# A change to a kernel

A Trainium2 kernel in Tile. Each change is traced through the code before it is run; then its result is given, and at the end why.

## The inputs

From the reference program:

~~~python
D_MODEL = 1024
BATCH = 1
SEQ = 256
DEPTH = 2
D_FF = 2816
CONV_K = 4
SSM_EXPAND = 2
SSM_INNER = SSM_EXPAND * D_MODEL
SSM_HEAD_DIM = 64
SSM_HEADS = SSM_INNER // SSM_HEAD_DIM
SSM_GROUPS = 4
SSM_STATE = 128
SSM_CONV_DIM = SSM_INNER + 2 * SSM_GROUPS * SSM_STATE
SSM_CHUNK = 128
DN_HEADS = 8
DN_HEAD_K = 128
DN_HEAD_V = 128
DN_K_DIM = DN_HEADS * DN_HEAD_K
DN_V_DIM = DN_HEADS * DN_HEAD_V
DN_CONV_DIM = 2 * DN_K_DIM + DN_V_DIM
DN_CHUNK = 64
IN_SPLIT_SIZES = (SSM_INNER, SSM_CONV_DIM, SSM_HEADS,
                  DN_CONV_DIM, DN_V_DIM, DN_HEADS, DN_HEADS,
                  D_MODEL, D_MODEL)
IN_DIM = sum(IN_SPLIT_SIZES)
EPS = 1e-6
kernel_name = "hybrid_ssd_gdn_macaron_trunk"
_drawn_inputs = setup_inputs
def setup_inputs(seed: int = 0) -> dict:
    key = jax.random.key(seed)
    k = jax.random.split(key, 23)
    f32 = jnp.float32
    def dense(kk, shape, fan_in):
        return jax.random.normal(kk, shape, f32) * fan_in ** -0.5
    def gain(kk, shape):
        return 1.0 + 0.02 * jax.random.normal(kk, shape, f32)
    def dt_bias(kk, shape):
        u = jax.random.uniform(kk, shape, f32)
        dt = jnp.exp(u * (math.log(0.1) - math.log(1e-3)) + math.log(1e-3))
        return dt + jnp.log(-jnp.expm1(-dt))
    def a_log(kk, shape):
        return jnp.log(jax.random.uniform(kk, shape, f32, 1.0, 16.0))
    L = DEPTH
    return {
        "x": jax.random.normal(k[0], (BATCH, SEQ, D_MODEL), f32),
        "ffn1_norm": gain(k[1], (L, D_MODEL)),
        "ffn1_w_in": dense(k[2], (L, D_MODEL, 2 * D_FF), D_MODEL),
        "ffn1_w_out": dense(k[3], (L, D_FF, D_MODEL), D_FF),
        "mix_norm": gain(k[4], (L, D_MODEL)),
        "w_in": dense(k[5], (L, D_MODEL, IN_DIM), D_MODEL),
        "ssm_conv_w": dense(k[6], (L, CONV_K, SSM_CONV_DIM), CONV_K),
        "ssm_conv_b": 0.02 * jax.random.normal(k[7], (L, SSM_CONV_DIM), f32),
        "ssm_dt_bias": dt_bias(k[8], (L, SSM_HEADS)),
        "ssm_a_log": a_log(k[9], (L, SSM_HEADS)),
        "ssm_d": 1.0 + 0.1 * jax.random.normal(k[10], (L, SSM_HEADS), f32),
        "ssm_norm": gain(k[11], (L, SSM_INNER)),
        "ssm_w_branch": dense(k[12], (L, SSM_INNER, D_MODEL), SSM_INNER),
        "dn_conv_w": dense(k[13], (L, CONV_K, DN_CONV_DIM), CONV_K),
        "dn_dt_bias": dt_bias(k[14], (L, DN_HEADS)),
        "dn_a_log": a_log(k[15], (L, DN_HEADS)),
        "dn_norm": gain(k[16], (L, DN_HEAD_V)),
        "dn_w_branch": dense(k[17], (L, DN_V_DIM, D_MODEL), DN_V_DIM),
        "w_out": dense(k[18], (L, D_MODEL, D_MODEL), D_MODEL),
        "ffn2_norm": gain(k[19], (L, D_MODEL)),
        "ffn2_w_in": dense(k[20], (L, D_MODEL, 2 * D_FF), D_MODEL),
        "ffn2_w_out": dense(k[21], (L, D_FF, D_MODEL), D_FF),
        "final_norm": gain(k[22], (D_MODEL,)),
    }
def setup_inputs(seed=0):
    import zlib
    import numpy as np
    out = dict(_drawn_inputs(seed))
    spreads = {}
    factors = {'ffn1_norm': 3.879,
     'ssm_conv_b': 2.948,
     'ssm_norm': 17.561,
     'dn_norm': 29.208,
     'ffn2_norm': 5.748,
     'final_norm': 7.957}
    for name, (base, spread) in spreads.items():
        noise = np.random.default_rng([zlib.crc32(name.encode()), seed]).standard_normal(out[name].shape)
        drawn = base * np.exp(spread * noise) if base else spread * noise
        out[name] = __import__('jax').numpy.asarray(drawn.astype(out[name].dtype))
    for name, factor in factors.items():
        out[name] = (out[name] * factor).astype(out[name].dtype)
    return out
~~~

## The kernel

This version passes the check below. Parts that the changes do not touch are left out, as marked.

~~~python
from contextlib import ExitStack
import concourse.bass as bass
import concourse.tile as tile
from concourse import mybir
from concourse._compat import with_exitstack
F32 = mybir.dt.float32
F32R = mybir.dt.float32r
I32 = mybir.dt.int32
AF = mybir.ActivationFunctionType
ALU = mybir.AluOpType
AX = mybir.AxisListType
PSUM = bass.MemoryType.PSUM
DRAM = bass.MemoryType.DRAM
P = 128
D = 1024
S = 256
DEPTH = 2
FF = 2816
EPS = 1e-6
KT = D // P
FC = FF // 256
HS = 32
GS = 4
HD = 8
UNITS = 126
LPW = 48 * 5 + 16 + 1
RPW = 112
CW = 8 * P + 2
PRI = 400
NRAW = 5
NSPL = 5
@with_exitstack
def trunk_kernel(ctx, tc, x, wst, wsm, norms, lpar, rpar, cst, out):
    nc = tc.nc
    V, A, G, PE = nc.vector, nc.scalar, nc.gpsimd, nc.tensor
    cpool = ctx.enter_context(tc.tile_pool(name="cpool", bufs=1))
    wpool = ctx.enter_context(tc.tile_pool(name="wpool", bufs=1))
    slots = ctx.enter_context(tc.tile_pool(name="slots", bufs=1))
    s2 = ctx.enter_context(tc.tile_pool(name="s2", bufs=9))
    sm = ctx.enter_context(tc.tile_pool(name="sm", bufs=1))
    accp = ctx.enter_context(tc.tile_pool(name="accp", bufs=4, space=PSUM))
    trp = ctx.enter_context(tc.tile_pool(name="trp", bufs=4, space=PSUM))
    dram = ctx.enter_context(tc.tile_pool(name="dram", bufs=2, space=DRAM))
    def act(o, i, func=AF.Copy, **kw):
        return A.activation(out=o, in_=i, func=func, **kw)
    def tt(o, a, b, op):
        return V.tensor_tensor(out=o, in0=a, in1=b, op=op)
    def stt(o, a, s, b, op0, op1):
        return V.scalar_tensor_tensor(out=o, in0=a, scalar=s, in1=b, op0=op0, op1=op1)
    def ts(o, a, s1, op0, sc2=None, op1=None):
        if op1 is None:
            return V.tensor_scalar(out=o, in0=a, scalar1=s1, scalar2=None, op0=op0)
        return V.tensor_scalar(out=o, in0=a, scalar1=s1, scalar2=sc2, op0=op0, op1=op1)
    def f(ap):
        return ap.bitcast(F32)
    def tmp2(name):
        return s2.tile([P, 512], F32, tag="s2", name=name)
    def trb(name):
        return trp.tile([P, 512], F32, tag="tr", name=name)
    def accb(name):
        return accp.tile([P, 512], F32, tag="acc", name=name)
    def small(shape, name, bufs=2):
        return sm.tile(shape, F32, tag=name, name=name, bufs=bufs)
# ... lines 64 to 66 left out
    def load(j):
        r = wpool.tile([P, 1024], F32, tag="wraw", name="wraw", bufs=NRAW)
        state["last"] = nc.sync.dma_start(r[:], wst[j // 2, :, (j % 2) * 1024 : (j % 2 + 1) * 1024])
        raws[j] = r
    def prep(j):
        r = raws.pop(j)
        hi = wpool.tile([P, 1024], F32R, tag="whi", name="whi", bufs=NSPL)
        lo = wpool.tile([P, 1024], F32R, tag="wlo", name="wlo", bufs=NSPL)
        act(hi[:], r[:])
        tt(lo[:], r[:], f(hi[:]), ALU.subtract)
        halves[j] = (hi, lo)
    def ahead(key, n, fn):
        while state[key] < min(n, n_halves):
            fn(state[key])
            state[key] += 1
    def take():
        j = state["taken"]
        state["taken"] = j + 1
        ahead("loaded", j + NSPL + NRAW - 1, load)
        ahead("prepped", j + 1 if state["hold"] else j + NSPL, prep)
        return halves.pop(j)
    def rsqrt(o, v, shape):
        G.tensor_tensor(out=o, in0=v, in1=mhalf[:, 0:1].to_broadcast(shape), op=ALU.pow)
    def norm_vec(i):
        nw = cpool.tile([P, D], F32, tag="nw", name="nw")
        d = lambda: nc.sync.dma_start(nw[:], norms[i].partition_broadcast(P))
        if state["last"] is None:
            d()
        else:
            with tc.issue_after(state["last"].ins):
                d()
        return nw
    h = cpool.tile([P, 2, D], F32, name="h")
    cs = cpool.tile([P, CW], F32, name="cs")
# ... lines 101 to 110 left out
    ident = cs[:, 0:P]
    U = cs[:, P : 2 * P]
    UU = cs[:, P : 3 * P]
    LIMN = cs[:, 3 * P : 4 * P]
    LIMT = cs[:, 4 * P : 5 * P]
    SEL = [cs[:, 5 * P : 6 * P], cs[:, 6 * P : 7 * P]]
    LAST = cs[:, 7 * P : 8 * P]
    ones = cs[:, 8 * P : 8 * P + 1]
    mhalf = cpool.tile([P, 1], F32, name="mhalf")
    V.memset(mhalf[:], -0.5)
    Y = [cpool.tile([P, 512], F32, name=f"Y{i}") for i in range(2)]
    for y in Y:
        G.memset(y[:], 0.0)
    uTh = cpool.tile([P, KT, S], F32R, name="uTh")
    uTl = cpool.tile([P, KT, S], F32R, name="uTl")
    def rstd_of(t):
        ss = small([P, 2], "ss")
        for n in range(2):
            junk = tmp2("junk")
            act(junk[:], h[:, t, n * 512 : (n + 1) * 512], AF.Square, scale=1.0 / 32.0, accum_out=ss[:, n : n + 1])
        z = small([P, 2], "zz")
        ts(z[:, 0:1], ss[:, 0:1], ss[:, 1:2], ALU.add, EPS, ALU.add)
        rsqrt(z[:, 1:2], z[:, 0:1], [P, 1])
        return z[:, 1:2]
    def rms_chain(t, nw):
        r = rstd_of(t)
        hns = []
        for n in range(2):
            hn = tmp2("hn")
            ins = stt(hn[:], h[:, t, n * 512 : (n + 1) * 512], r, nw[:, n * 512 : (n + 1) * 512], ALU.mult, ALU.mult)
            hns.append(hn)
        for n in range(2):
            bank = trb("hnT")
            for k in range(4):
                PE.transpose(bank[:, k * P : (k + 1) * P], hns[n][:, k * P : (k + 1) * P], ident)
            oh = uTh[:, 4 * n : 4 * n + 4, t * P : (t + 1) * P]
            ol = uTl[:, 4 * n : 4 * n + 4, t * P : (t + 1) * P]
            bv = bank[:].rearrange("p (k t) -> p k t", k=4)
            act(oh, bv)
            tt(ol, bv, f(oh), ALU.subtract)
        return ins
    def norm_in(nw, add=None):
        for t in range(2):
            with tc.high_priority(offset=PRI):
                if add:
                    add(t)
                ins = rms_chain(t, nw)
            if t == 0:
                state["hold"] = False
                with tc.issue_after(ins.ins):
                    ahead("prepped", state["taken"] + 2, prep)
    def mm3(ps, lh, ll, rh, rl, start, stop):
        PE.matmul(ps, lh, rh, start=start, stop=False)
        PE.matmul(ps, lh, rl, start=False, stop=False)
        PE.matmul(ps, ll, rh, start=False, stop=stop)
    def mm3w(ps, wh, wl, mh, ml, start, stop):
        PE.matmul(ps, wh, mh, start=start, stop=False)
        PE.matmul(ps, wh, ml, start=False, stop=False)
        PE.matmul(ps, wl, mh, start=False, stop=stop)
    def tok_chunk(ps, first=False):
        groups = [[0, 1, 2, 3]] if first else [[0, 1], [2, 3]]
        for grp in groups:
            ws = [(q, take()) for q in grp]
            for t in range(2):
                for q, (wh, wl) in ws:
                    for k in range(2):
                        kt = 2 * q + k
                        mm3(
                            ps[t][:],
                            uTh[:, kt, t * P : (t + 1) * P],
                            uTl[:, kt, t * P : (t + 1) * P],
                            wh[:, k * 512 : (k + 1) * 512],
                            wl[:, k * 512 : (k + 1) * 512],
                            kt == 0,
                            kt == KT - 1,
                        )
    def chan_chunk(ps):
        ws = [take(), take()]
        for a in range(2):
            for q in range(2):
                wh, wl = ws[q]
                for k in range(4):
                    kt = 4 * q + k
                    c0 = k * 256 + a * P
                    mm3w(
                        ps[:, a * 256 : (a + 1) * 256],
                        wh[:, c0 : c0 + P],
                        wl[:, c0 : c0 + P],
                        uTh[:, kt, :],
                        uTl[:, kt, :],
                        kt == 0,
                        kt == KT - 1,
                    )
    def out_chunks(ps, stat, ks, last, group=1):
        for g0 in range(0, len(ks), group):
            kk = ks[g0 : g0 + group]
            ws = [(k, take()) for k in kk]
            for t in range(2):
                order = [(k, n) for n in range(2) for k in range(len(kk))]
                if t == 1:
                    order = [(k, n) for k in range(len(kk)) for n in range(2)]
                for k, n in order:
                    k, (wh, wl) = ws[k]
                    sh, sl = stat(k, t)
                    mm3(
                        ps[t][n][:], sh, sl,
                        wh[:, n * 512 : (n + 1) * 512], wl[:, n * 512 : (n + 1) * 512],
                        k == 0, k == last,
                    )
    def close(po, stat, n_k, nw):
        out_chunks(po, stat, list(range(n_k - NSPL)), n_k - 1)
        state["hold"] = True
        out_chunks(po, stat, list(range(n_k - NSPL, n_k)), n_k - 1, group=NSPL)
        def add(t):
            for n in range(2):
                hv = h[:, t, n * 512 : (n + 1) * 512]
                stt(hv, po[t][n][:], 0.5, hv, ALU.mult, ALU.add)
        if nw is None:
            return add
        norm_in(nw, add)
    def ffn(nxt):
        gh = [slots.tile([P, 8, S], F32R, tag=t_, name="gh") for t_ in ("sA", "sB", "sC")]
        gl = [slots.tile([P, 8, S], F32R, tag=t_, name="gl") for t_ in ("sD", "sE", "sF")]
        def split(k0, bv):
            oh = gh[k0 // 8][:, k0 % 8 : k0 % 8 + 2, :]
            ol = gl[k0 // 8][:, k0 % 8 : k0 % 8 + 2, :]
            act(oh, bv)
            tt(ol, bv, f(oh), ALU.subtract)
        ps = [accb("f0"), accb("f1")]
        tok_chunk(ps, first=True)
# ... lines 241 to 246 left out
        for c in range(FC - 1):
            g2 = tmp2("g2")
            for a in range(2):
                pc = accb("fc")
                chan_chunk(pc)
                sg = s2.tile([P, S], F32, tag="ca", name="sg", bufs=2)
# ... lines 253 to 261 left out
        po = [[accb("o"), accb("o")] for _ in range(2)]
        def stat(k, t):
            return (gh[k // 8][:, k % 8, t * P : (t + 1) * P], gl[k // 8][:, k % 8, t * P : (t + 1) * P])
        return close(po, stat, 22, nxt)
    def mixer(l, nxt):
        with tc.issue_after(state["last"].ins):
            lp = cpool.tile([P, LPW], F32, tag="lp", name="lp")
            nc.sync.dma_start(lp[:], lpar[l])
            rp = cpool.tile([P, RPW], F32, tag="rp", name="rp")
            nc.sync.dma_start(rp[:], rpar[l].partition_broadcast(P))
            wsr = s2.tile([P, KT, 48], F32, tag="s2", name="wsr")
            nc.sync.dma_start(wsr[:], wsm[l])
        wsh = cpool.tile([P, KT, 48], F32R, tag="wsh", name="wsh")
        wsl = cpool.tile([P, KT, 48], F32R, tag="wsl", name="wsl")
# ... lines 276 to 281 left out
        yz = [slots.tile([P, 2, 512], F32, tag=f"y{g}", name="yz") for g in range(GS)]
        def z_unit(g, first=False):
            ps = [accb("z0"), accb("z1")]
            tok_chunk(ps, first=first)
            for t in range(2):
                act(yz[g][:, t, :], ps[t][:], AF.Silu)
        def conv(ps, ti, dest, bias):
            cp = lp[:, 5 * ti : 5 * ti + 5]
            ca = s2.tile([P, S], F32, tag="ca", name="ca", bufs=2)
            if bias:
                act(ca[:], ps, AF.Identity, scale=cp[:, 3:4], bias=cp[:, 4:5])
            else:
                act(ca[:], ps, AF.Copy, scale=cp[:, 3:4])
            for j in range(1, 4):
                stt(ca[:, j:], ps[:, : S - j], cp[:, 3 - j : 4 - j], ca[:, j:], ALU.mult, ALU.add)
            act(dest, ca[:].rearrange("p (c i) -> p c i", c=4), AF.Silu)
        z_unit(0, first=True)
# ... lines 299 to 303 left out
        rows = sm.tile([40, 2, P], F32, tag="rows", name="rows", bufs=1)
        rdram = dram.tile([40, S], F32, tag="rdram", name="rdram")
        gbt = []
        def scalars():
# ... lines 308 to 310 left out
            smT = s2.tile([48, S], F32, tag="s2", name="smT")
# ... lines 312 to 316 left out
            scr = s2.tile([P, 5, 2, 40], F32, tag="s2", name="scr")
            xb, ax, z, s_, q_ = (scr[:, i] for i in range(5))
            tt(xb, pv[:, :, 0:40], rp[:, None, 0:40].to_broadcast([P, 2, 40]), ALU.add)
            act(dq[:, :, 8:16], pv[:, :, 40:48], AF.Tanh, scale=0.5)
            ts(dq[:, :, 8:16], dq[:, :, 8:16], 0.5, ALU.mult, 0.5, ALU.add)
            ea = small([P, 40], "ea", 1)
            act(ea[:], alog, AF.Exp)
            stt(ax, xb, -1.0, xb, ALU.mult, ALU.max)
            act(z, ax, AF.Exp, scale=-1.0)
            ts(s_, z, 2.0, ALU.add)
            V.reciprocal(out=s_, in_=s_)
            tt(s_, s_, z, ALU.mult)
            tt(q_, s_, s_, ALU.mult)
            ts(z, q_, 1.0 / 15.0, ALU.mult)
            for d_ in (13.0, 11.0, 9.0, 7.0, 5.0, 3.0):
                stt(z, z, 1.0 / d_, q_, ALU.add, ALU.mult)
            stt(z, z, 1.0, s_, ALU.add, ALU.mult)
            ts(ax, xb, 0.0, ALU.max)
            stt(sp[:], z, 2.0, ax, ALU.mult, ALU.add)
            stt(la[:], sp[:], -1.0, ea[:, None, :].to_broadcast([P, 2, 40]), ALU.mult, ALU.mult)
            yield
            psr = trb("psr")
            for t in range(2):
                PE.matmul(psr[0:40, t * 256 : (t + 1) * 256], la[:, t, :], UU, start=True, stop=True)
            pr = psr[:].rearrange("p (t c) -> p t c", t=2)
            V.tensor_copy(rows[0:32], pr[0:32, :, 0:P])
# ... lines 343 to 345 left out
            for t in range(2):
                PE.transpose(pac[:, t * 40 : (t + 1) * 40], rows[:, t, :], ident[0:40, 0:40])
            V.tensor_copy(ac[:], pac[:, 0:80].rearrange("p (t c) -> p t c", t=2))
            V.tensor_copy(dq[:, :, 0:8], ac[:, :, 32:40])
            yield
            psp = trb("psp")
            for c in range(4):
                PE.matmul(psp[:, c * 16 : (c + 1) * 16], SEL[c % 2], dq[:, c // 2, :], start=True, stop=True)
            for a in range(2):
                V.tensor_copy(
# ... lines 356 to 360 left out
        kP = slots.tile([P, 4, 4, 2, 64], F32, tag="sA", name="kP")
        qP = slots.tile([P, 4, 4, 2, 64], F32, tag="sB", name="qP")
        Q = slots.tile([P, 16, P], F32, tag="sC", name="Q")
        AT = slots.tile([P, 16, P], F32, tag="sD", name="AT")
        T = slots.tile([P, 16, P], F32, tag="sE", name="T")
        TT = slots.tile([P, 16, P], F32, tag="sF", name="TT")
        kd = slots.tile([P, 3, 4, P], F32, tag="sG", name="kd")
        vb = slots.tile([P, 4, 4, P], F32, tag="sH", name="vb")
        eA = small([P, 32], "eA", 1)
        dE = small([P, 32], "dE", 1)
        gl2 = small([P, 4, 4], "gl2", 1)
        dec = small([P, 4, 4], "dec", 1)
        egl = small([P, 8, 4], "egl", 1)
        eG = small([P, 4, 4], "eG", 1)
        c2 = small([P, 4, 4], "c2", 1)
        c3n = small([P, 4, 4], "c3n", 1)
        kq = small([P, 2, 4, 4], "kq", 1)
        oe = small([P, 4, 4], "oe", 1)
        def masks():
            for hp in range(4):
                gb = s2.tile([P, 2, 4, 64], F32, tag="s2", name="gb")
                nc.sync.dma_start(
                    gb[:].rearrange("p a c i -> p (a c i)"),
                    rdram[32 + 2 * hp : 34 + 2 * hp].rearrange("a b -> (a b)").partition_broadcast(P),
                )
                gbt.append(gb)
            for hp in range(4):
                gv = gbt[hp][:].rearrange("p a c i -> p c a i")
                for c in range(4):
                    ts(AT[:, 4 * hp + c].rearrange("p (a i) -> p a i", a=2), gv[:, c], Gp[:, hp, c : c + 1], ALU.subtract)
                for a in range(2):
                    V.tensor_copy(egl[:, 2 * hp + a, :], gbt[hp][:, a, :, 63])
                    tt(gl2[64 * a : 64 * a + 64, hp], gbt[hp][64 * a : 64 * a + 64, a, :, 63], Gp[64 * a : 64 * a + 64, hp], ALU.subtract)
            for hp in range(0, 4, 2):
                dT = AT[:, 4 * hp : 4 * hp + 8, :]
                dN = Q[:, 4 * hp : 4 * hp + 8, :]
                tt(dN, dT, LIMN[:, None, :].to_broadcast([P, 8, P]), ALU.max)
                tt(dT, dT, LIMT[:, None, :].to_broadcast([P, 8, P]), ALU.min)
                act(dN, dN, AF.Exp, scale=-1.0)
                act(dT, dT, AF.Exp)
            act(egl[:], egl[:], AF.Exp)
            lb = trb("lb")
            PE.matmul(lb[:, 0:32], LAST, ac[:, 0, 0:32], start=True, stop=True)
            tt(dE[:], lb[:, 0:32], ac[:, 0, 0:32], ALU.subtract)
            act(dE[:], dE[:], AF.Exp)
            act(eA[:], ac[:, 1, 0:32], AF.Exp)
            act(dec[:], gl2[:], AF.Exp)
            act(eG[:], Gp, AF.Exp)
        def sumsq(src, which, hp):
            x2 = tmp2("x2")
            act(x2[:], src[:, hp].rearrange("p c a i -> p (c a i)"), AF.Square)
            return x2
        qev = {}
        def k_unit(hp):
            ps = accb("kk")
            chan_chunk(ps)
            for a in range(2):
                conv(ps[:, a * S : (a + 1) * S], 2 * hp + a, kP[:, hp, :, a, :], False)
            x2 = sumsq(kP, 0, hp)
            def rest():
                nb = trb("nk")
                for c in range(4):
                    PE.matmul(nb[:, c : c + 1], x2[:, c * P : (c + 1) * P], ones, start=True, stop=True)
                ts(kq[:, 0, hp], nb[:, 0:4], EPS, ALU.add)
                c1 = small([P, 4], "c1")
                V.reciprocal(out=c1[:], in_=kq[:, 0, hp])
                tt(c1[:], c1[:], Bp[:, hp], ALU.mult)
                stt(c3n[:, hp], c1[:], -1.0, eG[:, hp], ALU.mult, ALU.mult)
                kkb = trb("kkb")
                for c in range(4):
                    kv = kP[:, hp, c].rearrange("p a i -> p (a i)")
                    PE.matmul(kkb[:, c * P : (c + 1) * P], kv, kv, start=True, stop=True)
                for c in range(4):
                    qv = Q[:, 4 * hp + c, :]
                    qev["ins"] = stt(qv, kkb[:, c * P : (c + 1) * P], c1[:, c : c + 1], qv, ALU.mult, ALU.mult)
                ktb = trb("ktb")
                for c in range(3):
                    PE.transpose(ktb[:, c * P : (c + 1) * P], kP[:, hp, c].rearrange("p a i -> p (a i)"), ident)
                for c in range(3):
                    act(kd[:, c, hp, :], ktb[:, c * P : (c + 1) * P], scale=dec[:, hp, c : c + 1])
                rsqrt(c2[:, hp], kq[:, 0, hp], [P, 4])
                G.tensor_tensor(out=c2[:, hp], in0=c2[:, hp], in1=Bp[:, hp], op=ALU.mult)
                yield
            return rest()
        def q_unit(hp):
            ps = accb("qq")
            chan_chunk(ps)
            for a in range(2):
                conv(ps[:, a * S : (a + 1) * S], 8 + 2 * hp + a, qP[:, hp, :, a, :], False)
            x2 = sumsq(qP, 1, hp)
            def rest():
                nb = trb("nq")
                for c in range(4):
                    PE.matmul(nb[:, c : c + 1], x2[:, c * P : (c + 1) * P], ones, start=True, stop=True)
                ts(kq[:, 1, hp], nb[:, 0:4], EPS, ALU.add)
                ts(oe[:, hp], kq[:, 1, hp], EPS * 128.0, ALU.mult)
                qkb = trb("qkb")
                for c in range(4):
                    PE.matmul(
                        qkb[:, c * P : (c + 1) * P],
                        kP[:, hp, c].rearrange("p a i -> p (a i)"),
                        qP[:, hp, c].rearrange("p a i -> p (a i)"),
                        start=True, stop=True,
                    )
                av = AT[:, 4 * hp : 4 * hp + 4, :].rearrange("p c i -> p (c i)")
                tt(av, av, qkb[:], ALU.mult)
                yield
            return rest()
        def v_unit(hp):
            ps = accb("vv")
            chan_chunk(ps)
            vP = s2.tile([P, 4, 2, 64], F32, tag="s2", name="vP")
            for a in range(2):
                conv(ps[:, a * S : (a + 1) * S], 16 + 2 * hp + a, vP[:, :, a, :], False)
            def rest():
                vtb = trb("vtb")
                for c in range(4):
                    PE.transpose(vtb[:, c * P : (c + 1) * P], vP[:, c].rearrange("p a i -> p (a i)"), ident)
                for c in range(4):
                    act(vb[:, c, hp, :], vtb[:, c * P : (c + 1) * P], scale=c2[:, hp, c : c + 1])
                yield
            return rest()
        def invert():
            dq1 = dram.tile([P, 16, 16], F32, tag="dq1", name="dq1")
            dq2 = dram.tile([P, 2, 16, 16], F32, tag="dq2", name="dq2")
# ... lines 486 to 490 left out
            X = s2.tile([P, 16, 16], F32, tag="s2", name="X")
            X2 = s2.tile([P, 2, 16, 16], F32, tag="s2", name="X2")
            with tc.issue_after(qev["ins"].ins):
                V.memset(X2[:], 0.0)
                V.memset(X2[:].rearrange("p a r s -> p (a r s)")[:, 0:256:17], 1.0)
            nc.sync.dma_start(X[:], dq1[:])
            yield
            Tl = X2[:, 0]
            tp = small([P, 64], "tp", 1)
            for c in range(15):
                n, m = 15 - c, c + 1
                t_ = tp[:, : n * m].rearrange("p (a b) -> p a b", a=n)
                tt(t_, X[:, c + 1 :, c : c + 1].to_broadcast([P, n, m]), Tl[:, c : c + 1, 0:m].to_broadcast([P, n, m]), ALU.mult)
                tt(Tl[:, c + 1 :, 0:m], Tl[:, c + 1 :, 0:m], t_, ALU.subtract)
            V.tensor_copy(X2[:, 1].rearrange("p r s -> p s r"), X2[:, 0])
# ... lines 506 to 510 left out
            yield
            def half_mm(bank, i, lhsT, rhs):
                for r in (0, 64):
                    PE.matmul(bank[r : r + 64, i * 64 : (i + 1) * 64], lhsT[:, r : r + 64], rhs, start=True, stop=True)
            for half in range(2):
                prs = list(range(8 * half, 8 * half + 8))
# ... lines 517 to 565 left out
        St = slots.tile([P, 2, 4, P], F32, tag="sI", name="St")
        so4 = small([P, 4, 4], "so4", 1)
        def recur():
            for c in range(4):
# ... lines 570 to 620 left out
                else:
                    act(ov, ob[:])
                o2 = tmp2("o2")
                act(o2[:], ov, AF.Square)
                so = small([P, 4], "so")
                V.tensor_reduce(out=so[:], in_=o2[:].rearrange("p (h d) -> p h d", h=4), axis=AX.X, op=ALU.add)
                stt(so[:], so[:], 1.0 / 128.0, oe[:, :, c], ALU.mult, ALU.add)
                rsqrt(so4[:, c], so[:], [P, 4])
                yield
                tt(vb[:, c], vb[:, c], so4[:, c, :, None].to_broadcast([P, 4, P]), ALU.mult)
        def drain(g):
            for _ in g:
                pass
        sc = scalars()
        next(sc)
        z_unit(1)
        drain(sc)
        masks()
        z_unit(2)
        rests = [k_unit(0)]
        for hp in range(1, 4):
            rests.append(k_unit(hp))
            drain(rests.pop(0))
        rests.append(q_unit(0))
        drain(rests.pop(0))
        inv = invert()
        next(inv)
        for hp in range(1, 4):
            rests.append(q_unit(hp))
            drain(rests.pop(0))
            if hp == 1:
                z_unit(3)
        next(inv)
        for hp in range(4):
            rests.append(v_unit(hp))
            drain(rests.pop(0))
        drain(inv)
        rc = recur()
        def zd_unit(hp):
            ps = accb("zd")
            chan_chunk(ps)
            act(zdT[:, 2 * hp : 2 * hp + 2, :].rearrange("p h t -> p (h t)"), ps[:], AF.Silu)
        def bc_unit(i, dst):
            ps = accb("bc")
            chan_chunk(ps)
            for a in range(2):
                conv(ps[:, a * S : (a + 1) * S], 24 + 2 * i + a, dst[:, 2 * i + a].rearrange("p (c i) -> p c i", c=4), True)
        BC = slots.tile([P, 8, S], F32, tag="sC", name="BC")
        zdT = slots.tile([P, 8, S], F32, tag="sE", name="zdT")
        for i in range(4):
            bc_unit(i, BC)
            if i == 0:
                drain(rests.pop(0))
            next(rc, None)
            if i % 2:
                zd_unit(i // 2)
                next(rc, None)
        BT = BC[:, 0:4]
        CT = BC[:, 4:8]
        cbt = slots.tile([P, 3, GS, P], F32, tag="sF", name="cbt")
        bt0 = cbt[:, 2]
        cbm = cbt[:, 0:2].rearrange("p t g l -> p g t l")
        def ssd_pre():
            btb = trb("btb")
            for g in range(GS):
                PE.transpose(btb[:, g * P : (g + 1) * P], BT[:, g, 0:P], ident)
            act(bt0.rearrange("p g n -> p (g n)"), btb[:])
            for gg in range(2):
                cbb = trb("cbb")
                for g in range(2):
                    for t in range(2):
                        PE.matmul(
                            cbb[:, (g * 2 + t) * P : (g * 2 + t + 1) * P],
                            BT[:, 2 * gg + g, t * P : (t + 1) * P], CT[:, 2 * gg + g, t * P : (t + 1) * P],
                            start=True, stop=True,
                        )
                tt(
                    cbm[:, 2 * gg : 2 * gg + 2],
                    cbb[:].rearrange("p (g t l) -> p g t l", g=2, t=2),
                    U[:, None, None, :].to_broadcast([P, 2, 2, P]),
                    ALU.mult,
                )
            yield
        xsT = {}
        decs = {}
        def decay(g):
            dc = slots.tile([P, 8, 2, P], F32, tag=("sA", "sB")[g % 2], name="dc")
            nc.sync.dma_start(
                dc[:].rearrange("p h t l -> p (h t l)"),
                rdram[8 * g : 8 * g + 8].rearrange("a b -> (a b)").partition_broadcast(P),
            )
            tt(
                dc[:], dc[:],
                ac[:, :, 8 * g : 8 * g + 8].rearrange("p t h -> p h t")[:, :, :, None].to_broadcast([P, 8, 2, P]),
                ALU.subtract,
            )
            dv = dc[:].rearrange("p h t l -> p (h t l)")
            ts(dv, dv, 0.0, ALU.min)
            act(dv, dv, AF.Exp)
            tt(dc[:], dc[:], cbm[:, g, None].to_broadcast([P, 8, 2, P]), ALU.mult)
            decs[g] = dc
        def xs_unit(g, i):
            if i == 0:
                xsT[g] = slots.tile([P, 4, S], F32, tag=("sG", "sI")[g % 2], name="xsT")
            ps = accb("xs")
            chan_chunk(ps)
            for a in range(2):
                conv(
                    ps[:, a * S : (a + 1) * S], 32 + 4 * g + 2 * i + a,
                    xsT[g][:, 2 * i + a].rearrange("p (c i) -> p c i", c=4), True,
                )
        def ssd(g):
            dc = decs[g]
            hs = slice(8 * g, 8 * g + 8)
            def bc8(ap):
                return ap[:, :, None].to_broadcast([P, 8, 64])
            def v8(ap):
                return ap.rearrange("p (h d) -> p h d", h=8)
            xd, xt = [], []
            for t in range(2):
                xb_ = trb("xsb")
                for k in range(4):
                    PE.transpose(xb_[:, k * P : (k + 1) * P], xsT[g][:, k, t * P : (t + 1) * P], ident)
                d1 = tmp2("xD")
                d2 = tmp2("xdt")
                tt(v8(d1[:]), v8(xb_[:]), bc8(dsk[:, hs]), ALU.mult)
                tt(v8(d2[:]), v8(xb_[:]), bc8(sp[:, t, hs]), ALU.mult)
                xd.append(d1)
                xt.append(d2)
            xe = tmp2("xe")
            tt(v8(xe[:]), v8(xt[0][:]), bc8(dE[:, hs]), ALU.mult)
            yield
            stb = trb("stb")
            PE.matmul(stb[:], bt0[:, g, :], xe[:], start=True, stop=True)
            st = tmp2("st")
            act(st[:], stb[:])
            for t in range(2):
                yb = trb("ydb")
                for hh in range(8):
                    for r in (0, 64):
                        PE.matmul(
                            yb[r : r + 64, hh * 64 : (hh + 1) * 64], dc[:, hh, t, r : r + 64],
                            xt[t][:, hh * 64 : (hh + 1) * 64], start=True, stop=True,
                        )
                tt(xd[t][:], xd[t][:], yb[:], ALU.add)
            yob = trb("yob")
            PE.matmul(yob[:], CT[:, g, P : 2 * P], st[:], start=True, stop=True)
            yo = tmp2("yo")
            tt(v8(yo[:]), v8(yob[:]), bc8(eA[:, hs]), ALU.mult)
            tt(xd[1][:], xd[1][:], yo[:], ALU.add)
            ss = small([P, 2], "sss")
            for t in range(2):
                yv = yz[g][:, t, :]
                tt(yv, yv, xd[t][:], ALU.mult)
                jk = tmp2("jk")
                act(jk[:], yv, AF.Square, accum_out=ss[:, t : t + 1])
            ts(ss[:], ss[:], 1.0 / 512.0, ALU.mult, EPS, ALU.add)
            rr = small([P, 2], "srr")
            rsqrt(rr[:], ss[:], [P, 2])
            for t in range(2):
                yv = yz[g][:, t, :]
                act(yv, yv, scale=rr[:, t : t + 1])
            yield
        tg = [None, None]
        def gate(s_, n):
            if n == 0:
                tg[s_] = slots.tile([P, 2, D], F32, tag=("sA", "sD")[s_], name="tg")
            ps = [accb("g0"), accb("g1")]
            tok_chunk(ps)
            for t in range(2):
                act(tg[s_][:, t, n * 512 : (n + 1) * 512], ps[t][:], AF.Tanh, scale=0.5)
        for i in range(2):
            xs_unit(0, i)
            next(rc, None)
            zd_unit(2 + i)
            next(rc, None)
        drain(ssd_pre())
        drain(rc)
        brT = {}
        def dn_T(hp):
            bank = trb("oT")
            bv = bank[:].rearrange("p (a c i) -> p a c i", a=2, c=4)
            for c in range(4):
                PE.transpose(bv[:, :, c, :], vb[:, c, hp, :], ident)
            og = tmp2("og")
            stt(og[:], bank[:], dnw, zdT[:, 2 * hp : 2 * hp + 2, :].rearrange("p h t -> p (h t)"), ALU.mult, ALU.mult)
            oh = s2.tile([P, 2, S], F32R, tag="s2", name="bh")
            ol = s2.tile([P, 2, S], F32R, tag="s2", name="bl")
            act(oh[:].rearrange("p a t -> p (a t)"), og[:])
            tt(ol[:].rearrange("p a t -> p (a t)"), og[:], f(oh[:]).rearrange("p a t -> p (a t)"), ALU.subtract)
            brT[("d", hp)] = (oh, ol)
        def ss_T(j):
            bank = trb("yT")
            g, k0 = j // 2, (j % 2) * 2
            for k in range(2):
                for t in range(2):
                    c0 = (k0 + k) * P
                    PE.transpose(bank[:, k * S + t * P : k * S + (t + 1) * P], yz[g][:, t, c0 : c0 + P], ident)
            oh = s2.tile([P, 2, S], F32R, tag="s2", name="bh")
            ol = s2.tile([P, 2, S], F32R, tag="s2", name="bl")
            for k in range(2):
                w = snw[:, 2 * j + k : 2 * j + k + 1]
                act(oh[:, k], bank[:, k * S : (k + 1) * S], scale=w)
                stt(ol[:, k], bank[:, k * S : (k + 1) * S], w, f(oh[:, k]), ALU.mult, ALU.subtract)
            brT[("s", j)] = (oh, ol)
        def branch(kind, n, mk, nxt):
            ps = [[accb("b"), accb("b")] for _ in range(2)]
            for j in range(n):
                if j + 1 < n:
                    mk(j + 1)
                elif nxt:
                    nxt(0)
                oh, ol = brT.pop((kind, j))
                def stat(k, t):
                    return oh[:, k % 2, t * P : (t + 1) * P], ol[:, k % 2, t * P : (t + 1) * P]
                out_chunks(ps, stat, [2 * j, 2 * j + 1], 2 * n - 1, group=2)
            return ps
        decay(0)
        gate(1, 0)
        g0 = ssd(0)
        next(g0)
        xs_unit(1, 0)
        drain(g0)
        xs_unit(1, 1)
        decay(1)
        gate(1, 1)
        g1 = ssd(1)
        next(g1)
        xs_unit(2, 0)
        drain(g1)
        xs_unit(2, 1)
        decay(2)
        g2 = ssd(2)
        dn_T(0)
        ps = branch("d", 4, dn_T, None)
        m = tg[1]
        for t in range(2):
            for n in range(2):
                sl = slice(n * 512, (n + 1) * 512)
                stt(m[:, t, sl], m[:, t, sl], 1.0, ps[t][n][:], ALU.add, ALU.mult)
        xs_unit(3, 0)
        drain(g2)
        xs_unit(3, 1)
        decay(3)
        gate(0, 0)
        g3 = ssd(3)
        next(g3)
        gate(0, 1)
        drain(g3)
        ss_T(0)
        ps = branch("s", 8, ss_T, None)
        mh = slots.tile([P, KT, S], F32R, tag="sE", name="mh")
        ml = slots.tile([P, KT, S], F32R, tag="sH", name="ml")
        for t in range(2):
            for n in range(2):
                sl = slice(n * 512, (n + 1) * 512)
                mt = tmp2("mt")
                stt(mt[:], tg[0][:, t, sl], 1.0, ps[t][n][:], ALU.add, ALU.mult)
                tt(m[:, t, sl], m[:, t, sl], mt[:], ALU.add)
                bank = trb("mT")
                for k in range(4):
                    PE.transpose(bank[:, k * P : (k + 1) * P], m[:, t, n * 512 + k * P : n * 512 + (k + 1) * P], ident)
                oh = mh[:, 4 * n : 4 * n + 4, t * P : (t + 1) * P]
                ol = ml[:, 4 * n : 4 * n + 4, t * P : (t + 1) * P]
                bv = bank[:].rearrange("p (k t) -> p k t", k=4)
                act(oh, bv)
                tt(ol, bv, f(oh), ALU.subtract)
        po = [[accb("o"), accb("o")] for _ in range(2)]
        def stat(k, t):
            return mh[:, k, t * P : (t + 1) * P], ml[:, k, t * P : (t + 1) * P]
        close(po, stat, 8, nxt)
    norm_in(nw0)
    for l in range(DEPTH):
        ffn(norm_vec(3 * l + 1))
        mixer(l, norm_vec(3 * l + 2))
        add = ffn(norm_vec(3 * l + 3) if l + 1 < DEPTH else None)
    nw = norm_vec(3 * DEPTH)
    for t in range(2):
        add(t)
        r = rstd_of(t)
        for n in range(2):
            o = tmp2("fo")
            stt(o[:], h[:, t, n * 512 : (n + 1) * 512], r, nw[:, n * 512 : (n + 1) * 512], ALU.mult, ALU.mult)
            nc.sync.dma_start(out[t * P : (t + 1) * P, n * 512 : (n + 1) * 512], o[:])
def _layout(inp):
    import numpy as np
    f32 = np.float32
    def cols(w):
        n = w.shape[1] // 512
        a = w.reshape(2, 4, P, n, 512)
        return a.transpose(3, 0, 2, 1, 4).reshape(2 * n, P, 2048)
    def chans(w):
        n = w.shape[1] // 256
        return w.reshape(8, P, n, 256).transpose(2, 1, 0, 3).reshape(n, P, 2048)
    def rows(w):
        n = w.shape[0] // 256
        return w.reshape(n, 2, P, 1024).transpose(0, 2, 1, 3).reshape(n, P, 2048)
    wst, wsm, lpar, rpar, norms = [], [], [], [], []
    for l in range(DEPTH):
        def ffn(wi, wo):
            gate, up = wi[:, :FF], wi[:, FF:]
            wst.append(cols(np.concatenate([gate[:, :256], up[:, :256]], axis=1)))
            both = np.stack([gate[:, 256:].reshape(D, -1, P), up[:, 256:].reshape(D, -1, P)], axis=2)
            wst.append(chans(both.reshape(D, -1)))
            wst.append(rows(wo))
# ... lines 926 to 943 left out
        cw = np.zeros((48, P, 5), f32)
        dc = inp["dn_conv_w"][l]
        sc = inp["ssm_conv_w"][l]
        sb = inp["ssm_conv_b"][l]
# ... lines 948 to 970 left out
    U = (i[:, None] <= i[None, :]).astype(f32)
# ... lines 972 to 987 left out
def kernel(**inputs):
# ... lines 989 to 994 left out
    for name in ("x", "wst", "wsm", "norms", "lpar", "rpar", "cst"):
        a = np.ascontiguousarray(laid[name])
        arrays[f"in_{name}_dram"] = a
        args.append(nc.dram_tensor(f"in_{name}_dram", a.shape, mybir.dt.from_np(a.dtype), kind="ExternalInput").ap())
    args.append(nc.dram_tensor("out_dram", (S, D), F32, kind="ExternalOutput").ap())
# ... lines 1000 to 1004 left out
~~~

## The check

Each version is built for the chip and then run in the instruction-level simulator with its race detector on. The run must end, and the outputs must be finite and agree with the reference within bounds. A version can fail by a data race, a semaphore race, a deadlock, NaN or inf, wrong values, a read of memory that it has not written, or a refusal by the build. The simulator fills memory that was never written with NaN and refuses most reads of bytes that still belong to an earlier tile. Tile gives a tile its slot at its first write; tiles of one tag take their slots in the order in which the code first writes them, while other ready work may be reordered; a deadlock over slots is found when the kernel is built.

## Change 1, to the kernel above

~~~diff
--- before.py
+++ after.py
@@ -677,9 +677,9 @@
                 next(rc, None)
         BT = BC[:, 0:4]
         CT = BC[:, 4:8]
-        cbt = slots.tile([P, 3, GS, P], F32, tag="sF", name="cbt")
-        bt0 = cbt[:, 2]
-        cbm = cbt[:, 0:2].rearrange("p t g l -> p g t l")
+        cbt = slots.tile([P, 3 * GS, P], F32, tag="sF", name="cbt")
+        bt0 = cbt[:, 2 * GS :]
+        cbm = cbt[:, : 2 * GS].rearrange("p (g t) l -> p g t l", g=GS)
         def ssd_pre():
             btb = trb("btb")
             for g in range(GS):
@@ -715,9 +715,10 @@
                 ALU.subtract,
             )
             dv = dc[:].rearrange("p h t l -> p (h t l)")
-            ts(dv, dv, 0.0, ALU.min)
             act(dv, dv, AF.Exp)
-            tt(dc[:], dc[:], cbm[:, g, None].to_broadcast([P, 8, 2, P]), ALU.mult)
+            d3 = dc[:].rearrange("p h t l -> p h (t l)")
+            cb = cbm[:, g].rearrange("p t l -> p (t l)")[:, None].to_broadcast([P, 8, S])
+            stt(d3, d3, 1.0, cb, ALU.min, ALU.mult)
             decs[g] = dc
         def xs_unit(g, i):
             if i == 0:
~~~

### Trace

1. The diff, in order.
   - Hunk 1: `cbt` becomes `[P, 3 * GS, P]`, same pool, tag "sF", `bufs=1`. `bt0` becomes `cbt[:, 2 * GS :]`, and `cbm` becomes a g-major view of rows 0..7.
   - Hunk 2: `ts(dv, dv, 0.0, ALU.min)` is removed before the Exp. The closing multiply becomes one `stt` with a minimum against 1.0, over merged views `d3` and `cb`. No semaphore or PSUM bank is altered.

2. Does the new `cbt` fit its slot? The old size is 3·4·128·4 = 6144 bytes per partition, and 12·128·4 = 6144 is the same. `TT` under "sF" is 16·128·4 = 8192, so the slot size is unchanged. There is no space question.

3. Do the two views of `cbt` overlap? `bt0` is rows 8..11, elements 1024..1535. `cbm[:, g, t]` is row 2g+t: g=0 gives rows 0 and 1, g=2 gives rows 4 and 5, g=3 gives rows 6 and 7, ending at element 1023. They are disjoint. `bt0.rearrange("p g n -> p (g n)")` has steps 128 and 1 and merges to 512 elements, matching `btb[:]`. `bt0[:, g, :]` as a stationary operand is still `[P, P]`.

4. Does the producer fill `cbm` in the new order? `tt(cbm[:, 2 * gg : 2 * gg + 2], ...)` writes rows 0..3 for gg=0 and rows 4..7 for gg=1. The input is `cbb` split as `p g t l`, with bank column block g*2+t. Both sides are g, then t, then l, so every value lands under its own (g, t). `drain(ssd_pre())` is traced before `decay(0)`, so all eight rows have a writer before the first read, and Tile orders that read.

5. Is the merged operand legal? `cbm[:, g]` now has steps 128 and 1, so `p t l -> p (t l)` is one run of 256. In the old t-major layout, t stepped 512 and the merge would not have been possible. `[:, None].to_broadcast([P, 8, S])` gives steps 0 and 1 with counts 8 and 256. `d3` is `[P, 8, 256]`, steps 256 and 1. Shapes agree, all operands are SBUF F32, and 1.0 is an immediate. Output equals `in0` element for element, so in-place order is harmless.

6. Is the arithmetic the same? `stt(d3, d3, 1.0, cb, ALU.min, ALU.mult)` is min(exp(x), 1)·cb, and exp(min(x, 0)) equals min(exp(x), 1) in exact arithmetic. For x ≤ 0 the values agree. For x > 0 both give 1, times `cb`. If exp gives +inf, the minimum gives 1 before the multiplication, so no inf·0 is formed. Final values hold.

7. Can exp overflow on the way? Partition s, column l holds x = cum[l] − cum[s]. `la` is −`sp`·`ea`, negative, and `rows[0:32]` takes the products with `U`, a running sum over 128 positions. For s > l, x is positive, up to about the sum of |la| over 127 positions. `U` in `cbm` masks those entries only later.

8. How large with these inputs? `a_log` gives exp values from 1 to 16, and `dt_bias` gives dt from 0.001 to 0.1, log-uniform. The projection adds roughly unit noise, raising mean softplus by about 1.5. At a=16, dt=0.1 the sum is about 128·16·0.15 = 307. At a=8, dt=0.03 it is about 46. FP32 exp overflows above about 88.7, so a·dt above roughly 0.46 suffices. That region has a probability near 0.12 per head. Over 32 heads and two layers, about eight heads are expected to exceed it, and having none is very unlikely. The removed `ts(dv, dv, 0.0, ALU.min)` was the line that capped this; now `act(dv, dv, AF.Exp)` writes +inf into `dc`.

9. Is the infinity caught? `stt` removes it before `ssd` reads `dc`, so no output carries it. The Trainium skill's ScalarE activation page describes high saturation and +Inf→+Inf for exp, but does not state the result for a large finite input; IEEE fp32 exp gives +inf. The check lists NaN or inf as a failure, including a value that turns up on the way. Whether every intermediate store is inspected is not settled by the code.

10. Left out: `_layout`, parts of `scalars` and the `U` half of `cs`; the cumulative reading rests on `UU`, `U` and the printed slices. Ordering, space, layout and final values all close. The one surviving fault is +inf stored by the first `decay` whose group of heads has a steep decay, most likely in layer 0 or else layer 1. The forecast is a stop on a non-finite intermediate; the alternative is a pass, if only outputs are examined.

Verdict before the run: it produces NaN or inf (chance of passing: 36 in 100).

### Result

The version produced NaN or inf.

~~~text
NonfiniteError: dt.float32@dc_5101_set:[[2048, 128], [1, 2048]]_acted has 195 nonfinite elements, 0.0743865966796875%
~~~

## Trying a fix

Steps 7 to 9 found this. The message's `dc` has 128 partitions of 2048 elements, and "acted" fits `act(dv, dv, AF.Exp)`. Its 195 nonfinite elements are 0.0744% of 262144. The cap must precede the Exp; joining it to the subtraction needs no separate clamp pass.

~~~diff
--- before.py
+++ after.py
@@ -710,9 +710,7 @@
                 rdram[8 * g : 8 * g + 8].rearrange("a b -> (a b)").partition_broadcast(P),
             )
-            tt(
-                dc[:], dc[:],
-                ac[:, :, 8 * g : 8 * g + 8].rearrange("p t h -> p h t")[:, :, :, None].to_broadcast([P, 8, 2, P]),
-                ALU.subtract,
-            )
+            for hh in range(8):
+                for t in range(2):
+                    ts(dc[:, hh, t], dc[:, hh, t], ac[:, t, 8 * g + hh : 8 * g + hh + 1], ALU.subtract, 0.0, ALU.min)
             dv = dc[:].rearrange("p h t l -> p (h t l)")
             act(dv, dv, AF.Exp)
~~~

Each `ts` subtracts the `[P, 1]` column of `ac` for its head and t, then takes the minimum with 0.0, so Exp returns at most about 1 and cannot overflow. The later minimum stays harmless, and the merged `cbm` view is kept. Sixteen instructions of 128 elements replace one of 2048; no slot grows. `masks` already uses column scalars this way, and `rstd_of` a column with an immediate, so the remaining risk is a hidden second fault. Chance of passing: 94 in 100.

The patched version passed the check.

The run confirms that the cap before the Exp cures the fault; the patched version was not run on a chip. No order is added and the g-major `cbm` and merged multiply stay. Given up are the single subtraction, now sixteen instructions, and the purpose of the 1.0 minimum in `stt`, which could go. No run tested the new loop apart from that minimum. No other printed place needs mending.

## Why change 1 failed

The deciding rule is the check's: NaN or inf fails, and the message shows that an intermediate counts. Before the change, `ts(dv, dv, 0.0, ALU.min)` held every exponent at or below 0.

On a chip, likely only the checker objects: min(+inf, 1) is 1, and `cbm` then masks it. This is not run. The Trainium skill's ScalarE activation page gives +Inf→+Inf for exp.

The trace in hindsight. Steps 7 and 8 decided it: the removed clamp and the size of the exponent.

Step 9's doubt, "Whether every intermediate store is inspected is not settled by the code", is closed as far as this case needs: the run stopped on `dc`, not on an output. Step 9 is false where it says that the check lists "a value that turns up on the way": the check's text names NaN or inf and finite outputs, and only the message shows that an intermediate counts. Step 9 is also false about what the Trainium skill's ScalarE activation page leaves out: the page says that `exp` overflows far positive. The same step's assumption that exp of a large finite input yields infinity fits the simulator's message, and the patched version's pass agrees with it.

Step 8 guessed the projection's noise; step 7 leaned on left-out lines of `scalars`, as step 10 said. The layer remains open.

To carry over. When a clamp before an exponential is moved to after it, bound the unclamped argument over masked entries too, because this check rejects an infinity in an intermediate tile even if the next instruction would replace it.
